# A change to a kernel

A Trainium2 kernel in raw Bass. Each change is traced through the code before it is run; then its result is given, and at the end why.

## The inputs

From the reference program:

~~~python
D_MODEL = 1024
BATCH = 1
SEQ = 256
DEPTH = 2
CHUNK = 64
Q_BLOCK = 128
HEAD_DIM = 64
ATTN_HEADS = D_MODEL // 128
CONV_GROUPS = D_MODEL // 256
HGRN_HEADS = D_MODEL // 256
CONV_WIDTH = 3
ATTN_W = ATTN_HEADS * HEAD_DIM
CONV_C = CONV_GROUPS * HEAD_DIM
HGRN_W = HGRN_HEADS * HEAD_DIM
D_MIX = ATTN_W + CONV_C + HGRN_W
IN_SIZES = (ATTN_W, ATTN_W, ATTN_W, ATTN_HEADS,
            CONV_C, CONV_C, CONV_C,
            HGRN_W, HGRN_W, HGRN_W, HGRN_W)
D_IN = sum(IN_SIZES)
IN_SPLITS = [int(v) for v in np.cumsum(IN_SIZES)[:-1]]
D_FF = (7 * D_MODEL) // 2
N_EXPERTS = 8
TOP_K = 2
N_DENSE = (DEPTH + 1) // 2
N_MOE = DEPTH // 2
EPS = 1e-6
FORGET_BIAS_MEAN = 3.0
MASK_VALUE = -1e30
MASK_LOG_DECAY = -1e4
TINY = 1e-30
GRID_W = 64
A_HEADS = 8
A_KV_HEADS = 2
A_GROUP = A_HEADS // A_KV_HEADS
A_HEAD_DIM = 64
AXIAL_THETA = 10000.0
B_HEADS = 8
B_QK_DIM = 32
B_V_DIM = 2 * B_QK_DIM
B_ROT_DIM = B_QK_DIM // 4
ROPE_THETA = 500000.0
C_HEADS = 8
C_Q_RANK = 384
def setup_inputs(seed=0):
    out = dict(first_inputs(seed))
    for name, value in second_inputs(seed + 1).items():
        if name != "x":
            out[name + "_2"] = value
    return out
def setup_inputs(seed=0):
    import zlib
    import numpy as np
    out = dict(_drawn_inputs(seed))
    spreads = {}
    factors = {'hgrn_lb_logits': 6.948,
     'moe_router_b': 4.407,
     'ln1_g_2': 6.103,
     'a_q_norm_2': 8.0,
     'a_k_norm_2': 8.0,
     'b_lambda_2': 5.302,
     'b_subln_2': 8.0,
     'c_q_norm_2': 8.0,
     'c_kv_norm_2': 8.0,
     'ln2_g_2': 3.248,
     'final_g_2': 2.739}
    for name, (base, spread) in spreads.items():
        noise = np.random.default_rng([zlib.crc32(name.encode()), seed]).standard_normal(out[name].shape)
        drawn = base * np.exp(spread * noise) if base else spread * noise
        out[name] = __import__('jax').numpy.asarray(drawn.astype(out[name].dtype))
    for name, factor in factors.items():
        out[name] = (out[name] * factor).astype(out[name].dtype)
    return out
~~~

## The kernel

This version passes the check below. Parts that the changes do not touch are left out, as marked.

~~~python
import itertools
from contextlib import ExitStack
import numpy as np
import concourse.bass as bass
from concourse import mybir
F32 = mybir.dt.float32
F32R = mybir.dt.float32r
ACT = mybir.ActivationFunctionType
ALU = mybir.AluOpType
AX = mybir.AxisListType.X
P = 128
S = 256
NT = S // P
D = 1024
# ... lines 15 to 17 left out
NH = 8
SLOT = [0, 2, 1, 3]
UNIT = 2048
UC = UNIT // DK
# ... lines 22 to 33 left out
NE = 8
D_FF2 = 4096
G2 = D_FF2 // UC
NOPE, ROT = 64, 32
QW = NOPE + ROT
MIX1 = 17
MIX2 = 37
U_FIRST = 2 * MIX1 + 3 * G1
ROUNDS = S // P
GF = 512
GE = D_FF // GF
NG = NE * GE
PER_G = 6
U_MOE = PER_G * NG
U_SECOND = U_FIRST + U_MOE
U_ALL = U_SECOND + 2 * (MIX2 + 2 * G2)
MOE_ORDER = [0, 1, 2, 3]
# ... lines 51 to 54 left out
          conv=(26, 32), fbias=(32, 40), wf=(40, 104))
V1N = 104
V2 = dict(ln1=(0, 8), ln2=(8, 16), aq=(16, 17), ak=(17, 18), bsub=(18, 19), cq=(19, 22),
          ckv=(22, 24), lam=(24, 152), lam_init=(152, 153))
# ... lines 59 to 65 stand in the diff
    def next(self, k=1):
        self.n += k
        return self.n
class Counts:
    def __init__(self):
        self.of = {}
    def next(self, sem, k=1):
        return self.of.setdefault(sem.name, Count()).next(k)
    def now(self, sem):
        return self.of.setdefault(sem.name, Count()).n
class Heads:
    def __init__(self, pair, value, place, dst, keys=S, bias=None, decay=None, less=None):
        self.pair, self.value, self.place, self.dst = pair, value, place, dst
        self.keys, self.bias, self.decay, self.less = keys, bias, decay, less
class Projection:
    def __init__(self, dst, tokens=False, scale=1.0, func=ACT.Copy, then=None, layer=None, wide=None):
        self.dst, self.tokens, self.scale, self.func = dst, tokens, scale, func
        self.then, self.layer, self.wide = then, layer, wide
def build(nc, io):
    ctx = ExitStack()
    with ctx:
        def sem(name):
            return ctx.enter_context(nc.semaphore(name))
        x_loaded, small_loaded, tables_loaded, stored = (
            sem(n) for n in ("x_loaded", "small_loaded", "tables_loaded", "out_stored"))
        raw_landed = [sem(f"raw_landed{i}") for i in range(RAW)]
        hi_ready, lo_ready, unit_used = sem("hi_ready"), sem("lo_ready"), sem("unit_used")
        selectors_cast, consts_set, act_chain, dve_chain = sem("selectors_cast"), sem("consts_set"), sem("act_chain"), sem("dve_chain")
        squared, summed, rooted = sem("squared"), sem("summed"), sem("rooted")
        h_scaled, h_hi, h_ready, x_added = sem("h_scaled"), sem("h_hi"), sem("h_ready"), sem("x_added")
        drained = sem("projection_drained")
# ... lines 97 to 128 left out
            sem(n) for n in ("over_landed", "over_used", "over_tokens", "over_silu", "over_mult", "over_turned",
                             "over_hi", "over_lo"))
        over_out_hi, over_out_lo, over_scattered, over_added = (
            sem(n) for n in ("over_out_hi", "over_out_lo", "over_scattered", "over_added"))
# ... lines 133 to 138 stand in the diff
            sem(n) for n in ("branch_gated", "merged_hi", "merged_ready", "merged"))
        top = (nc.sbuf_base + 63) // 64 * 64
        def at(name, shape, offset, dtype=F32):
            return nc.alloc_sbuf_tensor_at(name, shape, dtype, offset=offset)
        def rows(shape):
            n = 4
            for x in shape[1:]:
                n *= x
            return (n + 31) // 32 * 32
        class Region:
            def __init__(self, start):
                self.top = start
            def put(self, name, shape, dtype=F32):
# ... lines 152 to 160 left out
        hT = base.put("hT", [P, DK, S])
# ... lines 162 to 182 left out
        PS = ctx.enter_context(nc.psum_tensor("PS", [P, 8, 512], F32))
        def banks(b, n):
            return PS[:, b:b + n, :].rearrange("p b c -> p (b c)")
# ... lines 186 to 266 left out
        tables = {n: c2.put(n, io[n].shape) for n in TABLES2[:-1]}
        selCT = c2.put("selCT", io["selCT"].shape, F32R)
# ... lines 269 to 277 left out
        chi = r.put("chi", [P, 5, S], F32R)
        clo = r.put("clo", [P, 5, S], F32R)
# ... lines 280 to 283 left out
        cc = r.put("cc", [P, 6, S])
# ... lines 285 to 292 left out
        qc = r.put("qc", [P, NH, S])
# ... lines 294 to 320 left out
        def fox_heads(l):
            jobs = []
            for t in range(NT):
                for c in range(2):
# ... lines 325 to 331 left out
                    jobs.append(Heads(
# ... lines 333 to 337 left out
                        dst=yT[:, 2 * c:2 * c + 2, t * P:(t + 1) * P]))
            return jobs
        def axial_heads():
            jobs = []
            for t in range(NT):
                for c in range(2):
# ... lines 344 to 346 left out
                    jobs.append(Heads(operands,
                                      value=lambda i, b: va[:, b, i // 2 * HD:(i // 2 + 1) * HD],
                                      place=lambda i: (HD * (i % 2), i // 2),
                                      dst=y2[:, c:4:2, t * P:(t + 1) * P]))
            return jobs
        def four_heads(t, c, operands, value, y_tiles, less=None):
            return Heads(lambda i: operands(4 * c + SLOT[i], t),
                         value=value and (lambda i, b: value(4 * c + SLOT[i], b)),
                         place=lambda i: (HD * (SLOT[i] % 2), SLOT[i] // 2),
                         dst=y2[:, y_tiles + 2 * c:y_tiles + 2 * c + 2, t * P:(t + 1) * P], less=less)
# ... lines 357 to 379 left out
        def sync_program(sp):
            def load(s):
                if s >= RAW:
                    sp.wait_ge(lo_ready, s - RAW + 1)
                if U_FIRST <= s < U_SECOND:
                    src = io["wm"][MOE_ORDER[s - U_FIRST]]
                else:
                    src = io["ws"][s if s < U_FIRST else s - U_MOE]
# ... lines 388 to 417 left out
        def scalar_program(act):
# ... lines 419 to 421 left out
            def after(sem, k=1):
                act.wait_ge(sem, C.next(sem, k))
# ... lines 424 to 431 left out
            def take():
                s = stream.next() - 1
                if s + LEAD < U_ALL:
                    split_hi(s + LEAD)
                return s + 1
# ... lines 437 to 450 left out
            def out_of(bank, dst, scale=1.0, func=ACT.Copy, wide=None):
                act.wait_ge(unit_used, take())
                src = PS[:, bank, :] if wide is None else PS[:, bank, :].rearrange("p (t c) -> p t c", t=wide)
                act.activation(dst, src, func, scale=scale).then_inc(drained, 1)
                C.next(drained)
            def fill(n=1):
                for _ in range(min(n, len(fillers))):
                    f = fillers.pop(0)
                    out_of(7, f.dst, f.scale, f.func, f.wide)
            def split_ahead():
                return (fillers.pop(0), take()) if fillers else None
            def take_out(filled):
                if filled:
                    f, used = filled
                    act.wait_ge(unit_used, used)
                    src = PS[:, 7, :] if f.wide is None else PS[:, 7, :].rearrange("p (t c) -> p t c", t=f.wide)
# ... lines 467 to 470 left out
            def head_root(bank, rows_, scale):
                after(hn_summed)
                act.activation(rs[0:rows_, :], PS[0:rows_, bank, 0:S], ACT.Sqrt, bias=epsc[0:rows_, :],
                               scale=scale).then_inc(hn_rooted, 1)
# ... lines 475 to 479 left out
            def attention(jobs, pbs, pts, fill_every=1):
# ... lines 481 to 483 left out
                for n in range(len(jobs) + 2):
                    filled = split_ahead() if n % fill_every == 0 else None
                    if n < len(jobs):
# ... lines 487 to 492 left out
                        for i in range(4):
                            src = pb[:, i, 0:w] if j.bias else sp[:, i // 2, i % 2, 0:w]
# ... lines 495 to 511 left out
            def first_mixer(l):
# ... lines 513 to 557 left out
                act.wait_ge(mixed_out, C.now(mixed_out))
                after(conv_ready)
                head_norm(yT[:], DK, 16, 1.0 / HD, hT[:])
                for j in range(DK // 2):
# ... lines 562 to 564 left out
                    act.activation(yhi[:, 2 * j:2 * j + 2, :], yT[:, 2 * j:2 * j + 2, :], ACT.Copy).then_inc(y_hi, 1)
                for j in range(DK // 2):
                    take()
            def cum_exp():
                after(cum_done)
                act.activation(qe[:].rearrange("p g l s -> p (g l s)"), banks(0, 4), ACT.Exp).then_inc(cum_exped, 1)
            def swiglu():
                def up(g):
                    i, used = g % 2, take()
                    take()
                    act.wait_ge(unit_used, used)
                    act.activation(sil[i][:], PS[:, 4 + 2 * i, :], ACT.Silu).then_inc(silu_done, 1)
                    after(act_mult)
                    act.activation(ahi[i][:], sil[i][:].rearrange("p (t s) -> p t s", t=2), ACT.Copy).then_inc(ff_hi, 1)
# ... lines 579 to 583 left out
            def routed(r):
                for i in range(16):
                    es, k, b = slice(4 * (i // DK), 4 * (i // DK) + 4), i % DK, i % 4 * 2
                    after(gathered)
                    act.activation(xghi[:, es, k, :], PS[:, b, :].rearrange("p (e s) -> p e s", e=4),
                                   ACT.Copy).then_inc(taken_act, 1)
                after(places_turned)
                act.activation(pm[:].rearrange("p e s -> p (e s)"), banks(0, 4), ACT.Copy).then_inc(places_taken, 1)
            def experts():
                def up(n):
                    take()
                    used = take()
                    act.wait_ge(unit_used, used)
# ... lines 597 to 599 left out
                def down(n):
                    take()
                    used = take()
                    if n % GE == GE - 1:
                        act.wait_ge(unit_used, used)
                        act.activation(ohi[:], banks(0, 2), ACT.Copy).then_inc(out_hi, 1)
                def turn():
                    after(moe_turned)
                    act.activation(mahi[:].rearrange("p f s -> p (f s)"), PS[:, 6, :], ACT.Copy).then_inc(moe_hi, 1)
# ... lines 609 to 615 left out
            def over_round(r):
# ... lines 617 to 619 left out
                with act.Fori(0, NE) as e:
                    act.activation(xshi[:].rearrange("p k s -> p (k s)"),
                                   xghi[:, bass.ds(e, 1), :, :].rearrange("p a k s -> p (a k s)").bitcast(F32),
                                   ACT.Copy).then_inc(over_tokens, 1)
                    act.activation(pms[:], pm[:, bass.ds(e, 1), :].rearrange("p a s -> p (a s)").bitcast(F32),
                                   ACT.Copy).then_inc(over_tokens, 1)
                    for g in range(GE):
# ... lines 627 to 630 left out
                        act.activation(mahi[:].rearrange("p f s -> p (f s)"), PS[:, 6, :], ACT.Copy).then_inc(over_hi, 1)
                    act.wait_ge(over_used, e * (PER_G * GE) + ((r - 1) * U_MOE + PER_G * GE + 1))
                    act.activation(ohi[:], banks(0, 2), ACT.Copy).then_inc(over_out_hi, 1)
                    act.wait_ge(over_added, e * 4 + ((r - 1) * NE * 4 + 4))
            def second_mixer(l):
# ... lines 636 to 640 left out
                act.wait_ge(drained, C.now(drained))
# ... lines 642 to 647 left out
                act.activation(va[:].rearrange("p t c -> p (t c)"), PS[:, 4, 0:S], ACT.Copy).then_inc(va_ready, 1)
                attention(axial_heads(), pb2, pt2)
                fill(max(0, len(fillers) - 15))
                fill()
                fill()
                C.next(rope_done)
                attention(diff_heads(), pb2, pt2, fill_every=2)
                act.wait_ge(mixed_out, C.now(mixed_out))
                head_norm(y2[:, 4:8, :], 4, 16, 1.0 / HD, hT[:, 0:4, :])
                C.next(hn_applied, 2)
                fill(max(0, len(fillers) - 12))
                act.wait_ge(drained, C.now(drained))
                act.wait_ge(hn_applied, C.now(hn_applied))
# ... lines 661 to 683 stand in the diff
                for n in range(3):
                    act.activation(y2hi[:, 4 * n:4 * n + 4, :], y2[:, 4 * n:4 * n + 4, :], ACT.Copy).then_inc(y_hi, 1)
                for jj in range(2):
                    for n in range(3):
                        take()
                    for i in range(2):
                        after(merged)
                        act.activation(mhi[:, 4 * jj + 2 * i:4 * jj + 2 * i + 2, :],
                                       mg[:, 4 * jj + 2 * i:4 * jj + 2 * i + 2, :], ACT.Copy,
                                       scale=0.5).then_inc(merged_hi, 1)
                for j in range(DK // 2):
                    take()
            def relu_ffn():
                def up(g):
                    i = g % 3
                    act.wait_ge(unit_used, take())
                    act.activation(rl[i][:], PS[:, 4 + i, :], ACT.Relu).then_inc(relu_done, 1)
                    after(relu_squared)
                    act.activation(bhi[i][:], rl[i][:].rearrange("p (t s) -> p t s", t=2), ACT.Copy).then_inc(ff_hi, 1)
# ... lines 703 to 722 left out
            act.activation(rows_hi_T[:].rearrange("p t d -> p (t d)"), banks(0, 4), ACT.Copy).then_inc(rows_hi, 1)
# ... lines 724 to 726 left out
            flag = act.value_load(overflow[0:1, 0:1], min_val=0, max_val=1)
            with act.If(flag > 0):
                for r in range(1, ROUNDS):
# ... lines 730 to 737 stand in the diff
            norm(8, split=False)
        def vector_program(dve):
            C = Counts()
            stream = Count()
            fillers = []
            def after(sem, k=1):
                dve.wait_ge(sem, C.next(sem, k))
            def step(ins):
                ins.then_inc(dve_chain, 1)
                dve.wait_ge(dve_chain, C.next(dve_chain))
# ... lines 748 to 751 left out
            def take():
                s = stream.next() - 1
                if s + LEAD < U_ALL:
                    split_lo(s + LEAD)
                return s + 1
# ... lines 757 to 771 left out
            def drain():
                take()
                C.next(drained)
            def fill(n=1):
                for _ in range(min(n, len(fillers))):
                    f = fillers.pop(0)
                    drain()
                    if f.then == "conv":
                        short_conv(f.layer)
# ... lines 781 to 796 left out
            def head_norm(dst, nt, rows_, gain, banks4):
                fill()
                head_inverse(rows_)
                fill()
                head_apply(dst, nt, gain, banks4)
            def rope(buf, nt, n, which, tmp):
                cos, sin = tables["cos" + which], tables["sin" + which]
                out = banks(0, (nt + 1) // 2).rearrange("p (t s) -> p t s", s=S)
                wide = lambda x: x[0:n, :].unsqueeze(1).to_broadcast([n, nt, S])
                fill()
                fill()
                after(rope_turned)
                dve.tensor_tensor(tmp, out[0:n, 0:nt, :], wide(sin), ALU.mult).then_inc(rope_taken, 1)
# ... lines 810 to 815 stand in the diff
                turns = list(itertools.accumulate(j.value is not None for j in jobs))
                C.next(turned, turns[-1])
                for n in range(len(jobs) + 2):
# ... lines 819 to 838 left out
                    if n < len(jobs):
# ... lines 840 to 850 left out
                        if j.value is None:
                            dve.wait_ge(probs_ready, C.now(probs_ready))
# ... lines 853 to 867 left out
            def short_conv(l):
                w = vec1(l, "conv").rearrange("p (t j) -> p t j", t=2)
                dve.wait_ge(drained, C.now(drained))
# ... lines 871 to 877 left out
                dve.tensor_tensor(pair(yT, 2), flat(cb), flat(cy), ALU.mult).then_inc(conv_ready, 1)
            def levels(t, vs):
                for v in vs:
# ... lines 881 to 883 left out
                    dst = aT[:, t, :] if v == 0 else am
                    dve.tensor_tensor(dst.rearrange("p (b g s) -> p b g s", b=2, g=2),
                                      PS[:, b:b + 2, 0:2 * P].rearrange("p b (g s) -> p b g s", g=2), mask,
                                      ALU.mult).then_inc(level_masked, 1)
                    after(level_masked)
                    if v:
                        dve.tensor_tensor(aT[:, t, :], aT[:, t, :], am[:], ALU.add).then_inc(level_added, 1)
# ... lines 891 to 899 left out
            def first_mixer(l):
# ... lines 901 to 904 left out
                dve.tensor_tensor(z, PS[:, 5, 0:NT * NH].rearrange("p (t h) -> p t h", t=NT), fb,
                                  ALU.add).then_inc(flogit_taken, 1)
                if l == 0:
                    after(small_loaded, 16 * 12)
                    dve.tensor_copy(selT[:], selT_in[:])
                    dve.tensor_copy(onehot[:], onehot_in[:]).then_inc(selectors_cast, 1)
# ... lines 911 to 973 left out
            def swiglu():
                def up(g):
                    i = g % 2
                    take()
                    used = take()
# ... lines 979 to 988 left out
                used = take()
# ... lines 990 to 1031 left out
            def routed(r):
# ... lines 1033 to 1035 left out
                dve.tensor_scalar(sl, slots, float(-P * r), None, ALU.add).then_inc(slots_shifted, 1)
# ... lines 1037 to 1049 left out
            def expert_to_x(e, q):
                after(scattered)
                dve.tensor_tensor(pair(xT, q), pair(xT, q), PS[:, 6 + q % 2, :], ALU.add).then_inc(expert_added, 1)
            def experts():
                def up(n):
                    for i in range(3):
                        take()
                    used = take()
                    after(moe_silu)
                    dve.wait_ge(unit_used, used)
                    e = n // GE
                    dve.scalar_tensor_tensor(out=mact[:], in0=msil[:], scalar=gsl[:, e:e + 1],
                                             in1=PS[:, 3 + 2 * (n % 2), :], op0=ALU.mult,
                                             op1=ALU.mult).then_inc(moe_mult, 1)
                def down(n):
                    take()
                    take()
                    if n % GE == GE - 1:
                        after(out_hi)
                        dve.tensor_tensor(olo[:], banks(0, 2), ohi[:].bitcast(F32), ALU.subtract).then_inc(out_lo, 1)
                def turn():
# ... lines 1071 to 1089 left out
            def over_round(r):
# ... lines 1091 to 1094 left out
                with dve.Fori(0, NE) as e:
# ... lines 1096 to 1099 left out
                    for g in range(GE):
# ... lines 1101 to 1103 left out
                        dve.scalar_tensor_tensor(out=mact[:], in0=msil[:], scalar=gs1[:], in1=PS[:, 3, :], op0=ALU.mult,
                                                 op1=ALU.mult).then_inc(over_mult, 1)
# ... lines 1106 to 1110 left out
                    dve.tensor_tensor(olo[:], banks(0, 2), ohi[:].bitcast(F32), ALU.subtract).then_inc(over_out_lo, 1)
                    for q in range(4):
                        dve.wait_ge(over_scattered, e * 4 + ((r - 1) * NE * 4 + q + 1))
                        dve.tensor_tensor(pair(xT, q), pair(xT, q), PS[:, 2 + q, :], ALU.add).then_inc(over_added, 1)
                    dve.wait_ge(over_added, e * 4 + ((r - 1) * NE * 4 + 4))
            def second_mixer(l):
# ... lines 1117 to 1121 left out
                step(dve.tensor_tensor(pr, lam[:, :, 0, :], lam[:, :, 1, :], ALU.mult))
                dve.tensor_reduce(nlam[:, 0:2], pr, AX, ALU.add).then_inc(lam_dotted, 1)
                after(lam_exped)
                step(dve.tensor_tensor(nlam[:, 2:3], nlam[:, 1:2], nlam[:, 0:1], ALU.subtract))
# ... lines 1126 to 1131 stand in the diff
                rope(qkb[:], 8, P, "B", hT[:])
                attention(diff_heads(), pb2, fill_every=2)
                g = nlam[:, 3:4]
                step(dve.tensor_scalar(g, vec2(l, "lam_init"), -1.0, 1.0, ALU.mult, ALU.add))
                step(dve.tensor_tensor(g, g, vec2(l, "bsub"), ALU.mult))
                head_norm(y2[:, 4:8, :], 4, 16, lambda t: g, [4, 5])
                fill(max(0, len(fillers) - 12))
                gains = lambda t: vec2(l, "cq")[:, t:t + 1] if t < 3 else vec2(l, "ckv")[:, t - 3:t - 2]
# ... lines 1140 to 1151 stand in the diff
                    dve.tensor_tensor(y2lo[:, 4 * n:4 * n + 4, :], y2[:, 4 * n:4 * n + 4, :],
                                      y2hi[:, 4 * n:4 * n + 4, :].bitcast(F32), ALU.subtract).then_inc(y_split, 1)
                for jj in range(2):
                    for n in range(3):
                        used = take()
                        dve.wait_ge(unit_used, used)
                        b = 4 + 2 * ((3 * jj + n) % 2)
                        for i in range(2):
                            dst = pair(mg, 2 * jj + i)
                            dve.scalar_tensor_tensor(out=dst if n == 0 else gs[i][:], in0=pair(sg, 4 * n + 2 * jj + i),
                                                     scalar=1.0, in1=PS[:, b + i, :], op0=ALU.add,
                                                     op1=ALU.mult).then_inc(gated, 1)
# ... lines 1164 to 1178 left out
            def relu_ffn():
                def up(g):
# ... lines 1181 to 1183 left out
                    dve.tensor_tensor(rl[i][:], rl[i][:], rl[i][:], ALU.mult).then_inc(relu_squared, 1)
# ... lines 1185 to 1191 left out
                used = take()
# ... lines 1193 to 1210 left out
            flag = dve.value_load(overflow[0:1, 0:1], min_val=0, max_val=1)
            with dve.If(flag > 0):
                for r in range(1, ROUNDS):
# ... lines 1214 to 1222 stand in the diff
            norm(8, split=False)
        def tensor_program(pe):
            C = Counts()
# ... lines 1226 to 1229 left out
            def after(sem, k=1):
                pe.wait_ge(sem, C.next(sem, k))
            def empty(b, n, sem):
                emptied[b:b + n] = [(sem, C.next(sem))] * n
            def claim(b, n=1):
                for sem, value in dict.fromkeys(x for x in emptied[b:b + n] if x):
                    pe.wait_ge(sem, value)
                emptied[b:b + n] = [None] * n
            def mm(out, a, b, start, stop):
                return pe.matmul(out, a, b, start=start, stop=stop, skip_group_check=True)
            def mm3(out, a_hi, a_lo, b_hi, b_lo, start, stop):
                mm(out, a_hi, b_hi, start, False)
                mm(out, a_hi, b_lo, False, False)
                return mm(out, a_lo, b_hi, False, stop)
            def take():
                s = stream.next() - 1
                pe.wait_ge(lo_ready, s + 1)
                return whi[s % SPLIT], wlo[s % SPLIT]
            def arrive(k):
                if k in coming:
                    pe.wait_ge(*coming.pop(k))
            def split_in_pairs(sem):
                for j in range(DK // 2):
                    coming[2 * j] = (sem, C.next(sem))
            def by_k(w, nk, cols):
                return w[:, 0:nk * cols].rearrange("p (k c) -> p k c", k=nk)
            def unit_T(bank, hi, lo):
                w_hi, w_lo = take()
                claim(bank)
                wh, wl = by_k(w_hi, DK, UC), by_k(w_lo, DK, UC)
                for f in range(2):
                    for k in range(DK):
                        arrive(k)
                        cs = slice(f * P, (f + 1) * P)
                        ins = mm3(PS[:, bank, f * S:(f + 1) * S], wh[:, k, cs], wl[:, k, cs], hi[:, k, :], lo[:, k, :],
                                  k == 0, k == DK - 1)
                ins.then_inc(unit_used, 1)
            def unit_tok(bank, hi, lo):
                w_hi, w_lo = take()
                claim(bank)
                wh, wl = by_k(w_hi, DK, UC), by_k(w_lo, DK, UC)
# ... lines 1271 to 1276 left out
                ins.then_inc(unit_used, 1)
            def fill(n=1):
                for _ in range(min(n, len(fillers))):
                    f = fillers.pop(0)
                    (unit_tok if f.tokens else unit_T)(7, hhi, hlo)
                    empty(7, 1, drained)
# ... lines 1283 to 1316 left out
            def rope(buf, nt, n, which):
                out = banks(0, (nt + 1) // 2).rearrange("p (t s) -> p t s", s=S)
                for t in range(nt):
                    ins = mm(out[0:n, t, :], tables["rot" + which][0:n, 0:n], buf[:, t, :], True, True)
                ins.then_inc(rope_turned, 1)
                empty(0, (nt + 1) // 2, rope_taken)
                fill()
# ... lines 1324 to 1438 left out
            def recurrence_out():
# ... lines 1440 to 1442 left out
                for h in range(4):
                    lo = HD * (h % 2)
                    for t in range(NT):
                        out = PS[lo:lo + HD, 5, (h // 2) * S + t * P:(h // 2) * S + (t + 1) * P]
                        hs = slice((h % 2 * 2 + h // 2) * P, (h % 2 * 2 + h // 2 + 1) * P)
# ... lines 1448 to 1495 left out
            def down(a_hi, a_lo, first, last):
                w_hi, w_lo = take()
# ... lines 1498 to 1500 left out
                for f in range(2):
                    for d in range(DK):
                        cs = slice(f * D + d * P, f * D + (d + 1) * P)
# ... lines 1504 to 1576 left out
            def scatter(q, bank, at_places):
                for f in range(2):
                    cs = slice((2 * q + f) * P, (2 * q + f + 1) * P)
# ... lines 1580 to 1591 left out
            def experts():
                def up(n):
                    e = n // GE
                    for i in range(4):
                        b = 2 + 2 * (n % 2) + i // 2
                        w_hi, w_lo = take()
                        if i % 2 == 0:
                            claim(b)
                        for k in range(4):
                            kk, cs = 4 * (i % 2) + k, slice(k * GF, (k + 1) * GF)
                            ins = mm3(PS[:, b, :], xghi[:, e, kk, :], xglo[:, e, kk, :], w_hi[:, cs], w_lo[:, cs],
                                      kk == 0, kk == DK - 1)
                        ins.then_inc(unit_used, 1)
                    empty(2 + 2 * (n % 2), 1, moe_silu)
                    empty(3 + 2 * (n % 2), 1, moe_mult)
                def down(n):
                    for i in range(2):
                        w_hi, w_lo = take()
# ... lines 1610 to 1613 left out
                        for f in range(2):
                            for c in range(2):
                                cs = slice(f * D + c * 512, f * D + (c + 1) * 512)
# ... lines 1617 to 1619 left out
                        ins.then_inc(unit_used, 1)
                    if n % GE == GE - 1:
                        empty(0, 2, out_lo)
                def turn(n):
# ... lines 1624 to 1629 left out
                for n in range(1, NG):
                    up(n)
                    if n % GE == 1 and n > 1:
                        pe.wait_ge(out_lo, C.now(out_lo))
# ... lines 1634 to 1641 left out
                pe.wait_ge(out_lo, C.now(out_lo))
                for q in range(4):
                    expert_to_x(NE - 1, q)
            def over_round(r):
                routed(r)
                with pe.Fori(0, NE) as e:
                    pe.wait_ge(over_tokens, e * 3 + ((r - 1) * NE * 3 + 3))
                    for g in range(GE):
                        n = (r - 1) * NG + g
                        for i in range(PER_G):
# ... lines 1652 to 1656 left out
                            for k in range(4):
                                if i < 4:
                                    kk, cs = 4 * (i % 2) + k, slice(k * GF, (k + 1) * GF)
                                    out, x_hi, x_lo = PS[:, 2 + i // 2, :], xshi[:, kk, :], xslo[:, kk, :]
                                    first, last = kk == 0, kk == DK - 1
                                else:
                                    ff, c = 2 * (i - 4) + k // 2, k % 2
                                    cs = slice(k // 2 * D + c * 512, k // 2 * D + (c + 1) * 512)
# ... lines 1665 to 1667 left out
                                ins = mm(out, x_lo.bitcast(F32), slow_raw[:, cs], False, last)
# ... lines 1669 to 1673 left out
            def second_mixer(l):
                for i in range(3):
                    unit_T(4 + i % 2, hhi, hlo)
                    empty(4 + i % 2, 1, drained)
                fillers.extend(waiting_projections2())
                head_norm(5, lambda t: selw[:, t, :], lambda t: selT[:, t, :], 16, hT, [4, 5])
                qa_done = C.now(hn_applied)
# ... lines 1681 to 1686 stand in the diff
                for t in range(NT):
                    ins = pe.transpose(PS[:, 4, t * P:(t + 1) * P], qa[:, 5, t * P:(t + 1) * P], ident[:])
                ins.then_inc(va_turned, 1)
                empty(4, 1, va_ready)
                pe.wait_ge(va_ready, C.now(va_ready))
                attention(axial_heads(), pb2, pt2)
                fill(max(0, len(fillers) - 15))
                qkb_done = C.now(drained)
                fill()
                claim(0, 4)
                pe.wait_ge(drained, qkb_done)
                rope(qkb[:], 8, P, "B")
                after(rope_done)
                attention(diff_heads(), pb2, pt2, fill_every=2)
# ... lines 1701 to 1732 stand in the diff
                        vh, vl = (w[:, k, :].rearrange("p (h c) -> p h c", h=NH)[:, :, NOPE:] for w in (wh, wl))
# ... lines 1734 to 1744 stand in the diff
                for jj in range(2):
                    for n in range(3):
                        b = 4 + 2 * ((3 * jj + n) % 2)
                        w_hi, w_lo = take()
                        claim(b, 2)
                        arrive(("y", n))
                        wh, wl = by_k(w_hi, 4, 512), by_k(w_lo, 4, 512)
                        for f in range(4):
                            for k in range(4):
                                cs = slice(f * P, (f + 1) * P)
                                ins = mm3(PS[:, b + f // 2, f % 2 * S:(f % 2 + 1) * S], wh[:, k, cs], wl[:, k, cs],
                                          y2hi[:, 4 * n + k, :], y2lo[:, 4 * n + k, :], k == 0, k == 3)
                        ins.then_inc(unit_used, 1)
# ... lines 1758 to 1775 left out
            with pe.If(flag > 0):
                for r in range(1, ROUNDS):
                    over_round(r)
# ... lines 1779 to 1787 stand in the diff
            norm(8, split=False)
        with nc.Block() as block:
            block.sync(sync_program)
# ... lines 1791 to 1793 left out
def constants():
# ... lines 1795 to 1825 left out
    row, col = angles(pos // 64, 32, 10000.0), angles(pos % 64, 32, 10000.0)
    spans = dict(A=(P, [(a + o, g) for a in (0, 64) for o, g in ((0, row), (32, col))]),
                 B=(P, [(a, angles(pos, 8, 500000.0)) for a in range(0, P, 32)]),
# ... lines 1829 to 1834 stand in the diff
    c["selC"] = sel_c
    c["selCT"] = np.ascontiguousarray((sel_c != 0).astype(f).transpose(2, 1, 0))
    c["onehot"] = np.repeat(np.eye(NH, dtype=f)[:, :, None], P, 2)
# ... lines 1838 to 1848 left out
def k_units(w, cols=UC):
    K, N = w.shape
    return w.reshape(K // P, P, N // cols, cols).transpose(2, 1, 0, 3).reshape(N // cols, P, -1)
# ... lines 1852 to 1858 left out
def pack(inp):
# ... lines 1860 to 1862 left out
    for l in range(DEPTH):
        w = w_in[l]
        qkv = k_units(w[:, 0:1536])
        c_x, c_b, c_c, r_q, r_f, r_i, r_g = k_units(w[:, 1544:1544 + 1792])
        units.append(np.stack([r_f, r_q, r_i, *qkv, c_x, c_b, c_c, r_g]))
        units.append(k_units(w_out[l]))
        if l == 0:
            a = np.stack([k_units(inp["ffn_w_gate"][0]), k_units(inp["ffn_w_up"][0])], 1)
            units += pipelined(a, down_units(inp["ffn_w_down"][0]))
    for l in range(DEPTH):
        w = inp["w_in_2"][l]
        perm = [h * HD + d for t in range(4) for h in (t, t + 4) for d in range(HD)]
        units.append(k_units(w[:, 0:512][:, perm]))
        units.append(k_units(w[:, 512:768]))
        units.append(k_units(w[:, 768:2304]))
# ... lines 1878 to 1886 stand in the diff
            for n in range(3):
                units.append(k_units(inp["w_branch_2"][l][n][:, jj * 512:(jj + 1) * 512], 512))
        units.append(k_units(inp["w_out_2"][l]))
        units += pipelined(k_units(inp["w_ff1_2"][l])[:, None], down_units(inp["w_ff2_2"][l]))
    arrays = {"ws": np.concatenate(units, 0)}
    wide = lambda w: w.reshape(NE, 2, 4, P, GE, GF).transpose(0, 4, 1, 3, 2, 5).reshape(NE, GE, 2, P, UNIT)
    dn = inp["moe_w_down"][0].reshape(NE, GE, 2, 2, P, D).transpose(0, 1, 2, 4, 3, 5).reshape(NE, GE, 2, P, UNIT)
    arrays["wm"] = np.concatenate([wide(inp["moe_w_gate"][0]), wide(inp["moe_w_up"][0]), dn], 2).reshape(U_MOE, P, UNIT)
    arrays["xT"] = by_part(np.ascontiguousarray(inp["x"][0])).transpose(0, 2, 1)
    rep = lambda v: np.broadcast_to(v, (P,) + v.shape)
    two = lambda v: np.concatenate([v, v])[:, None]
# ... lines 1898 to 1919 left out
def kernel(**inputs):
# ... lines 1921 to 1924 left out
    io = {k: nc.dram_tensor(f"in_{k}", a.shape, F32, kind="ExternalInput").ap() for k, a in arrays.items()}
    io["out"] = nc.dram_tensor("out_T", (P, DK, S), F32, kind="ExternalOutput").ap()
# ... lines 1927 to 1930 left out
~~~

## The check

Each version is built for the chip and then run in the instruction-level simulator with its race detector on. The run must end, and the outputs must be finite and agree with the reference within bounds. A version can fail by a data race, a semaphore race, a deadlock, NaN or inf, wrong values, a read of memory that it has not written, or a refusal by the build. The simulator fills memory that was never written with NaN and refuses most reads of bytes that still belong to an earlier tile.

## Change 1, to the kernel above

~~~diff
--- before.py
+++ after.py
@@ -59,7 +59,7 @@
 V2N = 153
 LAMBDA_INIT = [0.8 - 0.6 * float(np.exp(-0.3 * l)) for l in range(DEPTH)]
 TABLES1 = ("tri", "cmask", "bsum", "lmask", "onehot", "lbw")
-TABLES2 = ("cosA", "sinA", "rotA", "cosB", "sinB", "rotB", "cosC", "sinC", "rotC", "selC", "selCT")
+TABLES2 = ("cosA", "sinA", "rotA", "cosB", "sinB", "rotB", "cosC", "sinC", "selC", "selCT")
 class Count:
     def __init__(self):
         self.n = 0
@@ -133,6 +133,7 @@
         lam_dotted, lam_exped = sem("lam_dotted"), sem("lam_exped")
         rope_turned, rope_taken, rope_done = (
             sem(n) for n in ("rope_turned", "rope_taken", "rope_done"))
+        keys_done = sem("keys_done")
         va_turned, va_ready, kr_ready, latent_hi, latent_ready = (
             sem(n) for n in ("va_turned", "va_ready", "kr_ready", "latent_hi", "latent_ready"))
         gated, merged_hi, merged_ready, merged = (
@@ -661,23 +662,23 @@
                 head_norm(cc[:, 0:5, :], 5, 16, 1.0, hT[:, 0:5, :])
                 after(hn_applied, 3)
                 act.activation(chi[:], cc[:, 0:5, :], ACT.Copy).then_inc(latent_hi, 1)
-                fill()
-                fill()
                 after(rope_done)
                 act.activation(kc[NOPE:QW, :, :], cc[NOPE:QW, 5:6, :].to_broadcast([ROT, NH, S]),
                                ACT.Copy).then_inc(kr_ready, 1)
                 fill(len(fillers))
                 for i in range(2):
                     act.wait_ge(unit_used, take())
-                    act.activation(qc[0:QW, 4 * i:4 * i + 4, :],
-                                   banks(4 + 2 * i, 2).rearrange("p (h s) -> p h s", s=S)[0:QW, :, :], ACT.Copy,
+                    act.activation(qc[0:NOPE, 4 * i:4 * i + 4, :],
+                                   banks(2 * i, 2).rearrange("p (h s) -> p h s", s=S)[0:NOPE, :, :], ACT.Copy,
                                    scale=QW ** -0.5).then_inc(drained, 1)
-                act.wait_ge(unit_used, take())
+                used = take()
+                after(keys_done)
                 act.activation(kc[0:NOPE, :, :], banks(4, 4).rearrange("p (h s) -> p h s", s=S)[0:NOPE, :, :],
                                ACT.Copy).then_inc(drained, 1)
+                act.wait_ge(unit_used, used)
                 act.activation(vc[:].rearrange("p t c -> p (t c)"), banks(0, 2), ACT.Copy).then_inc(drained, 1)
                 C.next(drained, 4)
-                C.next(rope_done)
+                C.next(rope_done, 2)
                 attention(latent_heads(), pb2, pt2)
                 act.wait_ge(mixed_out, C.now(mixed_out))
                 act.wait_ge(mixed, C.now(mixed))
@@ -730,8 +731,6 @@
                     over_round(r)
             for l in range(DEPTH):
                 norm(4 + 2 * l)
-                if l == 0:
-                    after(tables_loaded, 16 * len(TABLES2))
                 second_mixer(l)
                 norm(5 + 2 * l)
                 relu_ffn()
@@ -810,6 +809,16 @@
                 step(dve.tensor_tensor(buf, buf, wide(cos), ALU.mult))
                 after(rope_taken)
                 dve.tensor_tensor(buf, buf, tmp, ALU.add).then_inc(rope_done, 1)
+                C.next(rope_done)
+            def rope_c(dst, src, turned_src, tmp, scale):
+                wide = lambda x: x.unsqueeze(1).to_broadcast([ROT, src.shape[1], S])
+                dve.scalar_tensor_tensor(out=tmp, in0=turned_src, scalar=scale, in1=wide(tables["sinC"][QW:P, :]),
+                                         op0=ALU.mult, op1=ALU.mult)
+                dve.scalar_tensor_tensor(out=dst, in0=src, scalar=scale, in1=wide(tables["cosC"][NOPE:QW, :]),
+                                         op0=ALU.mult, op1=ALU.mult).then_inc(rope_taken, 1)
+                C.next(rope_taken)
+                dve.wait_ge(rope_taken, C.now(rope_taken))
+                dve.tensor_tensor(dst, dst, tmp, ALU.add).then_inc(rope_done, 1)
                 C.next(rope_done)
             def attention(jobs, pbs, fill_every=1):
                 turned_before = C.now(turned)
@@ -1126,6 +1135,9 @@
                 step(dve.tensor_tensor(nlam[:, 2:3], nlam[:, 2:3], vec2(l, "lam_init"), ALU.subtract))
                 step(dve.tensor_scalar(nlam[:, 3:4], vec2(l, "aq"), HD ** -0.5, None, ALU.mult))
                 head_norm(qa, 5, 16, lambda t: nlam[:, 3:4] if t < 4 else vec2(l, "ak"), [4, 5])
+                if l == 0:
+                    after(tables_loaded, 16 * len(TABLES2))
+                    dve.tensor_copy(selCT[:], tables["selCT"][:]).then_inc(selectors_cast, 1)
                 rope(qa[:, 0:5, :], 5, P, "A", hT[:, 0:5, :])
                 attention(axial_heads(), pb2)
                 fill(max(0, len(fillers) - 15))
@@ -1140,12 +1152,14 @@
                 head_norm(cc, 5, 16, gains, [4, 5])
                 after(latent_hi)
                 dve.tensor_tensor(clo[:], cc[:, 0:5, :], chi[:].bitcast(F32), ALU.subtract).then_inc(latent_ready, 1)
-                rope(cc[0:QW, 5:6, :], 1, QW, "C", hT[0:QW, 0:1, :])
+                rope_c(cc[NOPE:QW, 5:6, :], cc[NOPE:QW, 5:6, :], cc[QW:P, 5:6, :], hT[NOPE:QW, 0:1, :], 1.0)
                 fill(len(fillers))
-                for i in range(3):
-                    take()
+                for i in range(2):
+                    dve.wait_ge(unit_used, take())
+                    hs, out = slice(4 * i, 4 * i + 4), banks(2 * i, 2).rearrange("p (h s) -> p h s", s=S)
+                    rope_c(qc[NOPE:QW, hs, :], out[NOPE:QW, :, :], out[QW:P, :, :], hT[NOPE:QW, hs, :], QW ** -0.5)
+                take()
                 C.next(drained, 4)
-                rope(qc[0:QW, :, :], NH, QW, "C", hT[0:QW, :, :])
                 attention(latent_heads(), pb2)
                 for n in range(3):
                     after(y_hi)
@@ -1214,9 +1228,6 @@
                     over_round(r)
             for l in range(DEPTH):
                 norm(4 + 2 * l)
-                if l == 0:
-                    after(tables_loaded, 16 * len(TABLES2))
-                    dve.tensor_copy(selCT[:], tables["selCT"][:]).then_inc(selectors_cast, 1)
                 second_mixer(l)
                 norm(5 + 2 * l)
                 relu_ffn()
@@ -1681,6 +1692,9 @@
                 fill()
                 claim(0, 3)
                 pe.wait_ge(hn_applied, qa_done)
+                if l == 0:
+                    after(tables_loaded, 16 * len(TABLES2))
+                    after(selectors_cast)
                 rope(qa[:, 0:5, :], 5, P, "A")
                 after(rope_done)
                 claim(4)
@@ -1701,32 +1715,33 @@
                 head_norm(4, lambda t: selw[:, t, :], lambda t: selT[:, t, :], 16, hT, [4, 5])
                 fill(max(0, len(fillers) - 12))
                 head_norm(5, lambda t: tables["selC"][:, t, :], lambda t: selCT[:, t, :], 16, hT, [4, 5])
-                fill()
-                claim(0, 1)
-                rope(cc[0:QW, 5:6, :], 1, QW, "C")
-                C.next(rope_done)
                 fill(len(fillers))
+                C.next(rope_taken)
                 after(latent_ready)
                 for i in range(2):
                     w_hi, w_lo = take()
-                    claim(4 + 2 * i, 2)
-                    wh, wl = by_k(w_hi, 3, 4 * QW), by_k(w_lo, 3, 4 * QW)
-                    out = banks(4 + 2 * i, 2).rearrange("p (h s) -> p h s", s=S)
+                    claim(2 * i, 2)
+                    wh, wl = by_k(w_hi, 3, 4 * P), by_k(w_lo, 3, 4 * P)
+                    out = banks(2 * i, 2).rearrange("p (h s) -> p h s", s=S)
                     for h in range(4):
                         for k in range(3):
-                            cs = slice(h * QW, (h + 1) * QW)
-                            ins = mm3(out[0:QW, h, :], wh[:, k, cs], wl[:, k, cs], chi[:, k, :], clo[:, k, :],
+                            cs = slice(h * P, (h + 1) * P)
+                            ins = mm3(out[:, h, :], wh[:, k, cs], wl[:, k, cs], chi[:, k, :], clo[:, k, :],
                                       k == 0, k == 2)
                     ins.then_inc(unit_used, 1)
-                    empty(4 + 2 * i, 2, drained)
+                    empty(2 * i, 1, drained)
+                    empty(2 * i + 1, 1, rope_taken)
                 w_hi, w_lo = take()
                 wh, wl = by_k(w_hi, 2, UNIT // 2), by_k(w_lo, 2, UNIT // 2)
-                claim(0, 8)
+                claim(4, 4)
                 out = banks(4, 4).rearrange("p (h s) -> p h s", s=S)
                 for h in range(NH):
                     for k in range(2):
                         cs = slice(h * P, (h + 1) * P)
-                        mm3(out[:, h, :], wh[:, k, cs], wl[:, k, cs], chi[:, 3 + k, :], clo[:, 3 + k, :], k == 0, k == 1)
+                        ins = mm3(out[:, h, :], wh[:, k, cs], wl[:, k, cs], chi[:, 3 + k, :], clo[:, 3 + k, :],
+                                  k == 0, k == 1)
+                ins.then_inc(keys_done, 1)
+                claim(0, 2)
                 for t in range(NT):
                     ts = slice(t * P, (t + 1) * P)
                     for k in range(2):
@@ -1734,11 +1749,11 @@
                         ins = mm3(PS[:, t, :], chi[:, 3 + k, ts], clo[:, 3 + k, ts], vh, vl, k == 0, k == 1)
                 ins.then_inc(unit_used, 1)
                 empty(4, 4, drained)
-                empty(0, 4, drained)
-                claim(0, 4)
-                rope(qc[0:QW, :, :], NH, QW, "C")
-                after(rope_done)
+                keys_out = C.now(drained)
+                empty(0, 2, drained)
+                after(rope_done, 3)
                 after(kr_ready)
+                pe.wait_ge(drained, keys_out)
                 attention(latent_heads(), pb2, pt2)
                 for n in range(3):
                     coming["y", n] = (y_split, C.next(y_split))
@@ -1779,9 +1794,6 @@
             emptied[0:8] = [None] * 8
             for l in range(DEPTH):
                 norm(4 + 2 * l)
-                if l == 0:
-                    after(tables_loaded, 16 * len(TABLES2))
-                    after(selectors_cast)
                 second_mixer(l)
                 norm(5 + 2 * l)
                 relu_ffn()
@@ -1829,6 +1841,8 @@
                  C=(96, [(64, angles(pos, 32, 10000.0))]))
     for which, (n, sp) in spans.items():
         c["cos" + which], c["sin" + which], c["rot" + which] = rotary(n, sp)
+    turn = c.pop("rotC").sum(0)[NOPE:QW, None]
+    c["sinC"] = np.concatenate([c["sinC"], turn * c["sinC"][NOPE:QW]])
     sel_c = np.zeros((P, 5, 16), f)
     sel_c[:, 0:3, 0] = 1 / 384
     sel_c[:, 3:5, 1] = 1 / 256
@@ -1878,9 +1892,11 @@
         lat = np.zeros((D, 768), f)
         lat[:, 0:640] = w[:, 2304:2944]
         lat[:, 640 + 64:640 + 96] = w[:, 2944:2976]
+        lat[:, 640 + 96:640 + 112], lat[:, 640 + 112:] = w[:, 2960:2976], w[:, 2944:2960]
         units.append(k_units(lat))
         units.append(k_units(w[:, 2976:]))
-        uq = k_units(inp["c_w_uq_2"][l], 384)
+        both = [h * QW + d for h in range(NH) for d in [*range(QW), *range(QW - ROT // 2, QW), *range(NOPE, QW - ROT // 2)]]
+        uq = k_units(inp["c_w_uq_2"][l][:, both], 512)
         units.append(np.concatenate([uq, np.zeros((2, P, UNIT - uq.shape[2]), f)], 2))
         units.append(k_units(inp["c_w_ukv_2"][l], 1024))
         for jj in range(2):
~~~

### Trace

1. Hunks in order.
- `TABLES2` loses `rotC`; `selCT` stays last.
- A new semaphore `keys_done`.
- ACT: two `fill()` calls go; q copies read rows 0:64 of `banks(2*i, 2)`; the key copy waits on `keys_done`, the value copy on `used`; `C.next(rope_done, 2)`; the `tables_loaded` wait goes.
- DVE: new `rope_c`; the tables wait and the `selCT` cast move into `second_mixer`, after the first `head_norm`; three `rope_c` calls replace two `rope` calls.
- PE: its tables and `selectors_cast` waits move to just before `rope(..."A")`; the C ropes go; q uses banks 0-3 with 128 columns per head; keys use banks 4-7, values 0-1.
- Host: `sinC` grows to 128 rows; turned columns enter `lat` and `uq`.

2. Host shapes. `both` lists, per head, 96 columns, then 80..95, then 64..79: 128 columns, 1024 over 8 heads. `k_units(..., 512)` gives 2 units of 3*512 = 1536 columns, padded by 512 to 2048. There were 2 units before (768/384), so `MIX2` holds. The device reads `by_k(w_hi, 3, 4 * P)`, columns 0:1536, head h at h*128. In `lat`, 640+96:640+112 and 640+112:768 are 16 columns each.

3. Signs. The removed rope computed `mm(out, rot, buf)`, so out[m] = sum over k of rot[k,m]*buf[k]. With one entry per column, `rotC.sum(0)[m]` is that column's sign. The new rows 96:128 of `sinC` hold sign times sin, and PSUM rows 96:128 hold the partner value. The partner is taken as 16 away. The body of `rotary` is left out, so that pairing cannot be read off. The scale multiplies both terms once, and ACT no longer scales rows 64:96. The arithmetic agrees under that pairing.

4. Operand legality in `rope_c`. For the key, in0 is `cc[96:128]` and in1 `sinC[96:128]`; then both are at 64; the add reads `dst` and `tmp`, both at 64. No pair of SBUF inputs starts in different quadrants, the case the Trainium skill's VectorE page warns of. For q, in0 is PSUM and in1 SBUF, so only one PSUM tensor input. Shapes are [32,1,256] and [32,4,256]. `sinC` rows 96:128 exist because its tile takes the shape of `io["sinC"]`. Its bytes per partition are unchanged and `rotC` frees space.

5. Does the final add read `tmp` too early? The first product has no increment. The second has `.then_inc(rope_taken, 1)`, and DVE waits for the updated count before the add. VectorE's queue is strict FIFO, and the Trainium skill's PSUM page says engine-attached updates fire on completion, so the second product's increment follows the first product. The VectorE page warns that DRAIN alone does not protect a same-engine read-after-write; here a semaphore stands between. Closed by `dve.wait_ge(rope_taken, C.now(rope_taken))`.

6. Counts per second mixer. `rope_taken` from DVE: A, B, key, q0, q1 = 5. PE counts A and B in `rope`, the key by `C.next(rope_taken)`, and two in `empty(2 * i + 1, 1, rope_taken)`: 5. `rope_done`: 5. PE waits A, B, then `after(rope_done, 3)`: 5. ACT counts B, key and 2; its A count is in omitted lines, unchanged. The old ACT tail was 1 for a total of 4; now 2 for 5. `drained` from ACT: q0, q1, keys, values; PE counts in that order, with `keys_out` being the third.

7. PSUM reuse. For i=0, PE claims banks 0,1; ACT reads rows 0:64 and DVE rows 64:128 of both. Could the two collide? ACT touches quadrants 0-1 and DVE 2-3; the PSUM page says different quadrants of one bank run clean. Bank 0 is marked by `drained` and bank 1 by `rope_taken`; `claim(0, 2)` waits for both, and both readers finish both banks before their increment. Values then overwrite 0,1 only after that. q1's banks 2,3 are covered in turn by `after(rope_done, 3)` and `keys_out`, before any attention matmul.

8. Keys. The last key matmul increments `keys_done`; ACT reads banks 4-7 after it while PE writes banks 0-1, so the banks differ. ACT copies values only after `act.wait_ge(unit_used, used)`. The unit's weights stay held until the value matmul's increment.

9. Does PE read `vc` before ACT writes it? PE's explicit wait is only `keys_out`, one short of the value copy. ACT issues the value copy before `attention(latent_heads(), pb2, pt2)`, and the value products consume probabilities that come from ACT work issued later in that FIFO. A count for such work implies the copy completed. The omitted attention body holds the exact wait, but `probs_ready` and the two-step pipeline `len(jobs) + 2` point the same way. `qc[0:64]` precedes keys on ACT, `qc[64:96]` is covered by `rope_done`, and `kc[64:96]` by `after(kr_ready)`.

10. Can ACT's earlier `after(rope_done)` deadlock? DVE reaches the key `rope_c` after `head_norm`, `latent_hi` and `clo`, with no new filler in between. ACT has already issued `latent_hi`, having waited for `after(hn_applied, 3)`, so DVE's two head-norm fills were already served. PE takes no part in this rope. Closed by the order of `rope_c` before DVE's `fill(len(fillers))`.

11. Fill pairing and the q loop. All three engines now drain the same rest by `fill(len(fillers))`; one ACT, one DVE and one PE pair of fills disappear together (DVE's sat inside `rope`, PE's were one outside and one inside). In the q loop DVE takes unit s, splitting s+LEAD, then waits unit s used. Unit s+1 was split no later than `take` of s, and unit s+2 no later than `take` of s+1, for LEAD of at least 1. PE's q0 needs nothing from DVE's q0 rope, so there is no cycle. `claim(0, 2)` waits only for q0 work.

12. Is `cc` tile 5 drained before DVE reads it? The `lat` matrix is 3 units of two tiles, so tiles 4 and 5 drain together. ACT waits `drained` before squaring tile 4, and DVE passes `head_norm` only after ACT's root. The scratch `hT[64:96]` was last read by PE for that norm's sum, which precedes the root. q0 and q1 use disjoint head slices.

13. Moved table waits. Before the move point PE uses `selw` and `selT`, and DVE uses `vec2`; `norm(4)` ran before the old wait too. PE's `after(tables_loaded...)` and `after(selectors_cast)` precede `rotA`, `selC` and `selCT` uses. DVE waits before `cosA`. No printed ACT line reads a table. DVE casts after its `head_norm`, which PE has already served, so no cycle arises.

14. One question stays partly open: `tables` is built from `TABLES2[:-1]`, so the staging place of `tables["selCT"]` is in omitted lines. If it shared bytes with something written early in the mixer, the later cast would read other data. No printed line shows such sharing.

15. Weighing. No printed line yields a fault. The riskiest new access is DVE reading rows 64:128 of banks 0-1 while PE will refill them with values; it closes by `claim(0, 2)` with `rope_taken` on bank 1. The remaining doubt is the omitted staging of `selCT`, and after it the half-pairing of `rotary`. The forecast is a pass.

Verdict before the run: it passes the check (chance of passing: 77 in 100).

### Result

The version passed the check. It also gave the right result on a Trainium2 chip.

## Why change 1 passed

A near version failed with a data race:

~~~text
PsumBankConflict: PSUM bank conflict (core 0): PE WRITE(PS) and the earlier DVE READ(PS) both use PSUM bank 0, partitions 64-95, and nothing orders them: the earlier instruction is DVE instruction #1119 and engine PE is only synchronized with DVE instructions through #1117.
[cut]
~~~

From that version to this one:

~~~diff
--- before.py
+++ after.py
@@ -1717,4 +1717,5 @@
                 head_norm(5, lambda t: tables["selC"][:, t, :], lambda t: selCT[:, t, :], 16, hT, [4, 5])
                 fill(len(fillers))
+                C.next(rope_taken)
                 after(latent_ready)
                 for i in range(2):
~~~

The riskiest place is the refill of PSUM banks 0 and 1. PE writes the first query group there, DVE's `rope_c` reads rows 64:128, and PE then writes the value product `PS[:, t, :]` over it after `claim(0, 2)`. The claim waits for the `rope_taken` value that `empty(2 * i + 1, 1, rope_taken)` recorded from PE's own count.

DVE raises `rope_taken` once for the key, then once per query group, and PE has no claim for the key. `C.next(rope_taken)` before the loop skips that increment. Without it the first group's recorded value is the one the key's increment meets, so the claim can pass while DVE still reads the first group.

The near version lacks exactly that line. Its message names a PE write and a DVE read of bank 0, partitions 64-95, with PE synchronized only through #1117 and the read at #1119. Those partitions match `out[NOPE:QW, :, :]`, so the pair is likely the cosine product of the first group and the value matmul; the message names no source line. `drained` does not help, since it reports ACT's read of rows 0:64 only.

The Trainium skill's PSUM page makes two engines on one bank and quadrant at the same time a hardware error. The count rule comes from the code.

The trace in hindsight. The forecast was right. Step 6 decided it by counting five `rope_taken` increments on DVE against five on PE, "the key by `C.next(rope_taken)`"; step 7 tied that count to `claim(0, 2)`. The recount agrees: A, B, key and two query groups. Step 3 rested on the left-out body of `rotary`, step 9 on the left-out attention waits, step 12 partly on the left-out norm body, and step 14 on the left-out staging of `selCT`. The passing run settles steps 3 and 14 for the values, and shows no race at the value copy of step 9; the right result on the chip agrees.

To carry over. When a step that raises a shared semaphore no longer goes through the consumer's PSUM banks and loses its claim, recount every increment against the consumer's own counter. An increment that nobody claims must still be skipped, or each later claim waits one too low.
